# A change to a kernel

A Trainium2 kernel in raw Bass. Each change is traced through the code before it is run; then its result is given, and at the end why.

## The inputs

From the reference program:

~~~python
D_MODEL = 1024
BATCH = 1
SEQ = 512
DEPTH = 1
CHUNK = 64
SSD_HEADS = 8
SSD_HEAD_DIM = 64
SSD_WIDTH = SSD_HEADS * SSD_HEAD_DIM
SSD_GROUPS = 2
SSD_STATE = 128
CONV_WIDTH = 4
XBC_WIDTH = SSD_WIDTH + 2 * SSD_GROUPS * SSD_STATE
HGRN_HEADS = 4
HGRN_HEAD_DIM = 128
HGRN_WIDTH = HGRN_HEADS * HGRN_HEAD_DIM
HGRN_BLOCK = 32
MIX_WIDTH = SSD_WIDTH + HGRN_WIDTH
IN_WIDTH = SSD_WIDTH + XBC_WIDTH + SSD_HEADS + 4 * HGRN_WIDTH
N_EXPERT_GROUPS = 4
EXPERTS_PER_GROUP = 4
N_EXPERTS = N_EXPERT_GROUPS * EXPERTS_PER_GROUP
TOP_K = 2
EXPERT_DIM = 256
EPS = 1e-6
kernel_name = "hymba_ssd_hgrn2_hmoe_trunk"
_drawn_inputs = setup_inputs
def setup_inputs(seed: int = 0) -> dict:
    key = jax.random.key(seed)
    ks = jax.random.split(key, 24)
    f32 = jnp.float32
    nrm = lambda k, shp, sc: jax.random.normal(k, shp, f32) * sc
    dt0 = jnp.exp(jax.random.uniform(ks[5], (DEPTH, SSD_HEADS), f32, math.log(1e-3), math.log(1e-1)))
    return {
        "x": nrm(ks[0], (BATCH, SEQ, D_MODEL), 1.0),
        "norm_mix_w": 1.0 + nrm(ks[1], (DEPTH, D_MODEL), 0.02),
        "w_in": nrm(ks[2], (DEPTH, D_MODEL, IN_WIDTH), D_MODEL ** -0.5),
        "conv_w": nrm(ks[3], (DEPTH, CONV_WIDTH, XBC_WIDTH), CONV_WIDTH ** -0.5),
        "conv_b": nrm(ks[4], (DEPTH, XBC_WIDTH), 0.02),
        "dt_bias": dt0 + jnp.log(-jnp.expm1(-dt0)),
        "a_log": jnp.log(jax.random.uniform(ks[6], (DEPTH, SSD_HEADS), f32, 1.0, 16.0)),
        "d_skip": 1.0 + nrm(ks[7], (DEPTH, SSD_HEADS), 0.1),
        "ssd_norm_w": 1.0 + nrm(ks[8], (DEPTH, SSD_WIDTH), 0.02),
        "hgrn_lb_logits": nrm(ks[9], (DEPTH, HGRN_WIDTH), 0.1),
        "hgrn_norm_w": 1.0 + nrm(ks[10], (DEPTH, HGRN_WIDTH), 0.02),
        "w_out": nrm(ks[11], (DEPTH, MIX_WIDTH, D_MODEL), MIX_WIDTH ** -0.5),
        "norm_ffn_w": 1.0 + nrm(ks[12], (DEPTH, D_MODEL), 0.02),
        "router_group": nrm(ks[13], (DEPTH, D_MODEL, N_EXPERT_GROUPS), D_MODEL ** -0.5),
        "router_expert": nrm(ks[14], (DEPTH, D_MODEL, N_EXPERTS), D_MODEL ** -0.5),
        "w_gate": nrm(ks[15], (DEPTH, N_EXPERTS, D_MODEL, EXPERT_DIM), D_MODEL ** -0.5),
        "w_up": nrm(ks[16], (DEPTH, N_EXPERTS, D_MODEL, EXPERT_DIM), D_MODEL ** -0.5),
        "w_down": nrm(ks[17], (DEPTH, N_EXPERTS, EXPERT_DIM, D_MODEL), EXPERT_DIM ** -0.5),
        "final_norm_w": 1.0 + nrm(ks[18], (D_MODEL,), 0.02),
    }
def setup_inputs(seed=0):
    import zlib
    import numpy as np
    out = dict(_drawn_inputs(seed))
    spreads = {}
    factors = {'ssd_norm_w': 3.103, 'hgrn_norm_w': 3.097, 'norm_ffn_w': 2.897, 'final_norm_w': 2.906}
    for name, (base, spread) in spreads.items():
        noise = np.random.default_rng([zlib.crc32(name.encode()), seed]).standard_normal(out[name].shape)
        drawn = base * np.exp(spread * noise) if base else spread * noise
        out[name] = __import__('jax').numpy.asarray(drawn.astype(out[name].dtype))
    for name, factor in factors.items():
        out[name] = (out[name] * factor).astype(out[name].dtype)
    return out
~~~

## The kernel

This version passes the check below. Parts that the changes do not touch are left out, as marked.

~~~python
from contextlib import ExitStack
import concourse.bass as bass
from concourse import mybir
ALU = mybir.AluOpType
ACT = mybir.ActivationFunctionType
AX_X = mybir.AxisListType.X
F32 = mybir.dt.float32
F32R = mybir.dt.float32r
BF16 = mybir.dt.bfloat16
F16 = mybir.dt.float16
I32 = mybir.dt.int32
U32 = mybir.dt.uint32
P = 128
UNIT = 2048
EPS = 1e-6
BLK = 32
NEG = -1e30
NO_SLOT = 2048
LN_TERMS = (13, 11, 9, 7, 5, 3)
class Chain:
    def __init__(self, eng, sem):
        self.eng, self.sem, self.n = eng, sem, 0
    def mark(self, ins):
        self.n += 1
        ins.then_inc(self.sem, 1)
        return self.n
    def link(self, ins):
        self.mark(ins)
        self.eng.wait_ge(self.sem, self.n)
    def sync(self, n=None):
        self.eng.wait_ge(self.sem, self.n if n is None else n)
def trunk(nc, x, norm_mix_w, w_units, w_dt, conv_w, conv_b, dt_bias, a_log, d_skip, ssd_norm_w, hgrn_lb_logits,
          hgrn_norm_w, norm_ffn_w, w_cols, w_router, w_gate_up, w_down, final_norm_w, out):
    _, T, D = x.shape
    TT = T // P
    KD = D // P
    CONV = conv_w.shape[1]
    SH = dt_bias.shape[1]
    SW = ssd_norm_w.shape[1]
    XBC = conv_w.shape[2]
    SP = SW // SH
    HW = hgrn_norm_w.shape[1]
    HH = HW // P
    GS = 2
    HPG = SH // GS
    GW = SW // GS
    MT = (SW + HW) // P
    NE = w_gate_up.shape[0]
    G = w_router.shape[1] // KD - NE
    EG = NE // G
    FE = w_gate_up.shape[3] // KD
    assert T == 512 and D == 1024 and XBC == SW + 2 * GS * P and HPG * P == 512 and FE == 256
    UC = UNIT // KD
# ... lines 54 to 66 left out
    for kind, _ in units:
        groups += [(kind, {"f": "act", "i": "act", "x": "conv"}.get(kind, "dve"))] * 2
        unit_end.append(len(groups))
    def evacuated(g):
        who = groups[g][1]
        return who, sum(w == who for _, w in groups[:g + 1])
# ... lines 73 to 80 left out
    for n, (kind, _) in enumerate(units):
        unit_no.setdefault(kind, []).append(n)
    xgroup = [sum(groups[i][0] == "x" for i in range(g)) for g in range(len(groups))]
    U = unit_no
# ... lines 85 to 98 left out
    CONSTS = 6
    RAW = 3
    SPL = 2
    WSETS = 3
    HGB = 4
    HROW = D + 4
    NL = G + NE
    YB = 4
    with ExitStack() as ctx:
        def sb(name, shape, dt=F32):
            return ctx.enter_context(nc.sbuf_tensor(name, shape, dt))
        def sem(name):
            return ctx.enter_context(nc.semaphore(name))
# ... lines 112 to 116 left out
        bc = sb("bc", [P, D])
        Xf = sb("X", [P, HGB * HROW])
        X = Xf[:, 0:TT * D].rearrange("p (t n) -> p t n", t=TT)
# ... lines 120 to 122 left out
        ones = sb("ones", [P, P])
        upto = sb("upto", [P, P])
# ... lines 125 to 135 left out
        st = sb("st", [P, 6, 24])
# ... lines 137 to 146 left out
        def part(n):
            a = ofs[0]
            ofs[0] += n
            return arena[:, a:a + n]
        W = HH * P
# ... lines 152 to 166 left out
        S = part(W)
# ... lines 168 to 171 left out
        E = arena[:, conv0:conv0 + SH * P]
# ... lines 173 to 213 left out
        before = part(P // 2).bitcast(BF16)
# ... lines 215 to 219 left out
        early = [raw[:, 1, 0:D], raw[:, 1, D:2 * D], arena[:, 0:D], arena[:, D:2 * D]]
        late = [arena[:, a:a + D] for a in range(8 * D, 12 * D, D)]
        assert ofs[0] <= 22528
        wch, wcl = acth[:, 0:UNIT], actl[:, 0:UNIT]
        def down_high(e):
            return wh[:, 0, :] if e == NE - 1 else wch
        def down_low(e):
            return wl[:, 0, :] if e == NE - 1 else wcl
        gth = [acth[:, UNIT + b * D:UNIT + (b + 1) * D] for b in range(2)]
        gtl = [actl[:, UNIT + b * D:UNIT + (b + 1) * D] for b in range(2)]
        bank = [ctx.enter_context(nc.psum_tensor(f"bank{i}", [P, 512], F32)) for i in range(8)]
# ... lines 231 to 298 left out
        bc2_in = sem("bc2_in")
        bc3_in = sem("bc3_in")
        h2_st = sem("h2_st")
        rt_in = sem("rt_in")
# ... lines 303 to 336 left out
        gu_a = sem("gu_a")
        gu_b = sem("gu_b")
        sil_ok = sem("sil_ok")
        hid_ok = sem("hid_ok")
        hid_tr = sem("hid_tr")
        hh_ok = sem("hh_ok")
        hl_ok = sem("hl_ok")
        dn = sem("dn")
        y0_ok = sem("y0_ok")
        y1_ok = sem("y1_ok")
        next_ok = sem("next_ok")
        pool_tick = sem("pool_tick")
        res_ok = sem("res_ok")
        fsd_ok = sem("fsd_ok")
        fin_ok = sem("fin_ok")
        ra_in, rb_in, rc_in = ([sem(f"{n}{b}") for b in range(WSETS)] for n in ("ra_in", "rb_in", "rc_in"))
        gat_in = [sem(f"gat_in{j}") for j in range(HGB)]
        sca_out = [sem(f"sca_out{j}") for j in range(YB)]
        early_in = [sem(f"early_in{t}") for t in range(TT)]
        late_in = [sem(f"late_in{t}") for t in range(TT)]
        early_ok = sem("early_ok")
        six_v = sem("six_v")
        six_mm = sem("six_mm")
        six_ok = sem("six_ok")
        h2_dram = nc.dram_tensor("h2_dram", (T, HROW), F32, kind="Internal").ap()
        pairs_dram = nc.dram_tensor("pairs_dram", (2 * T, D), F32, kind="Internal").ap()
        AHEAD_DVE = ((gl_ok, 2), (hl_ok, 1), (hid_ok, 1))
        CAP = 112
        MOST = (T + CAP - 1) // CAP
        PERM = [(e % G) * EG + e // G for e in range(NE)]
        IN_SET = [(NE - w + WSETS - 1) // WSETS for w in range(WSETS)]
        PER_Y = NE // YB
        def later_rounds(eng, body):
            eng.wait_ge(routed, 1)
            n = eng.value_load(rounds[0:1, 0:1], min_val=1, max_val=MOST)
            with eng.If(n > 1):
                with eng.Fori(1, n) as r:
                    body(r, r * NE)
            return n
        def set_uses(r, e):
            return r * IN_SET[e % WSETS] + e // WSETS + 1
        def y_free(eng, r, e, first_round):
            if e >= YB or not first_round:
                eng.wait_ge(sca_out[e % YB], (r * PER_Y + e // YB) * 16)
        def wait_a(eng, r, blocks, half=0):
            eng.wait_ge(wla_ok, r * (2 * NE - 1) + 2 * blocks + half - (blocks >= 2))
        def front_src(u):
            kind, c = units[u]
            return w_units[((co if kind == "o" else 0) + c) // UC]
        def split_by(eng, u):
            if u in pool_units:
                eng.wait_ge(wlp_ok, pool_units.index(u) + 1)
            else:
                eng.wait_ge(wl_ok, u + 1 - sum(n < u for n in pool_units))
        block = ctx.enter_context(nc.Block())
        @block.sync
        def _(sp):
            for tt in range(TT):
                sp.dma_start(X[:, tt, :], x[0, tt * P:(tt + 1) * P, :]).then_inc(x_in[tt], 16)
                if tt == 1:
                    sp.dma_start(bc[:, :], norm_mix_w[0:1, :].broadcast_to([P, D])).then_inc(bc_in, 16)
            sp.dma_start(dtw[:, :], w_dt).then_inc(dtw_in, 16)
            sp.dma_start(raw[:, 0, :], front_src(0)).then_inc(raw_in[0], 16)
# ... lines 400 to 411 left out
            for u in range(1, n_front):
                if u == RAW:
                    sp.wait_ge(h_ok, TT)
                    sp.dma_start(bc[:, 0:SW], ssd_norm_w[0:1, :].broadcast_to([P, SW])).then_inc(mixw_in, 16)
                    sp.dma_start(bc[:, SW:SW + HW], hgrn_norm_w[0:1, :].broadcast_to([P, HW])).then_inc(mixw_in, 16)
                if u >= RAW:
                    split_by(sp, u - RAW)
# ... lines 419 to 421 left out
            sp.wait_ge(yg_ok, TT)
            sp.dma_start(bc[:, :], norm_ffn_w[0:1, :].broadcast_to([P, D])).then_inc(bc2_in, 16)
            sp.dma_start(wcol, w_cols[:, KD:2 * KD]).then_inc(rt_in, 16)
            sp.dma_start(rt[:, :, :].rearrange("p k n -> p (k n)"), w_router).then_inc(rt_in, 16)
            def load_a(e):
                sp.dma_start(raw_a[e % WSETS], w_gate_up[PERM[e], 0]).then_inc(ra_in[e % WSETS], 16)
            def load_b(e):
                sp.dma_start(raw_b[e % WSETS], w_gate_up[PERM[e], 1]).then_inc(rb_in[e % WSETS], 16)
            def load_c(e):
                sp.dma_start(raw_c[e % WSETS], w_down[PERM[e]]).then_inc(rc_in[e % WSETS], 16)
            def sp_round(r, base, first_round=False):
                for e in range(WSETS if first_round else 0, NE + 1):
                    held = base + e - WSETS + 1 if e >= WSETS else base
                    if e < NE:
                        if e == WSETS + 1:
                            sp.wait_ge(gu_a, base + 2)
                        else:
                            wait_a(sp, r, max(e - WSETS + 1, 0))
                        load_a(e)
                    if e - 1 >= (WSETS if first_round else 0):
                        before_c = base + e - WSETS if e > WSETS else base
                        sp.wait_ge(wlc_ok, before_c * 2)
                        load_c(e - 1)
                    if e < NE:
                        if e == 0:
                            sp.wait_ge(early_ok, r * TT)
                        else:
                            sp.wait_ge(wlb_ok, held * 2)
                        if first_round and e == WSETS:
                            sp.wait_ge(gat_in[0], 16)
                        load_b(e)
            def load_early(rows_done, first_round=False):
                for j in range(YB):
                    sp.wait_ge(sca_out[j], rows_done)
                if first_round:
                    wait_a(sp, 0, NE - 2)
                    sp.wait_ge(wlb_ok, (NE - 2) * 2)
                for tt in range(TT):
                    sp.dma_start(early[tt], pairs_dram[tt * P:(tt + 1) * P, :]).then_inc(early_in[tt], 16)
            def sp_later(r, base):
                sp_round(r, base)
                load_early(r * (16 * PER_Y) + 16 * PER_Y)
            load_c(0)
            split_by(sp, n_in + 1)
            load_a(0)
            load_b(1)
            load_c(1)
            split_by(sp, n_in + 2)
            load_a(1)
            load_a(2)
            split_by(sp, n_in + 3)
            load_b(0)
            load_b(2)
            load_c(2)
            sp_round(0, 0, True)
            sp.wait_ge(h2_ok, 2 * (n_front - n_in))
            sp.dma_start(bc[:, :], final_norm_w[None, :].broadcast_to([P, D])).then_inc(bc3_in, 16)
            load_early((PER_Y - 1) * 16, True)
            n = later_rounds(sp, sp_later)
            for j in range(YB):
                sp.wait_ge(sca_out[j], n * (16 * PER_Y))
            for tt in range(TT):
                sp.dma_start(late[tt], pairs_dram[T + tt * P:T + (tt + 1) * P, :]).then_inc(late_in[tt], 16)
            for tt in range(TT):
                sp.wait_ge(fin_ok, tt + 1)
                sp.dma_start(out[0, tt * P:(tt + 1) * P, :], late[tt]).then_inc(out_st, 16)
            sp.wait_ge(out_st, 16 * TT)
        @block.gpsimd
        def _(pool):
            ch = Chain(pool, pool_step)
            gp = nc.gpsimd
            gp.memset(eps[:, 0:1], EPS)
            gp.memset(eps[:, 1:2], 4 * EPS).then_inc(eps_ok, 1)
            gp.memset(ident[:, :], 0.0)
            gp.memset(identb[:, :], 0.0)
            gp.memset(ones[:, :], 1.0)
            gp.memset(upto[:, :], 1.0)
            gp.memset(negm[:, :], 0.0)
            gp.memset(reset[:, :, :], 1.0)
            ch.link(gp.memset(blockm[:, :], 1.0))
            for m in (ident, identb):
                gp.affine_select(out=m[:, :], in_=m[:, :], compare_op=ALU.not_equal, fill=1.0, base=0,
                                 pattern=[[-1, P]], channel_multiplier=1)
            gp.affine_select(out=upto[:, :], in_=upto[:, :], compare_op=ALU.is_ge, fill=0.0, base=0,
                             pattern=[[1, P]], channel_multiplier=-1)
            gp.affine_select(out=negm[:, :], in_=negm[:, :], compare_op=ALU.is_ge, fill=NEG, base=0,
# ... lines 508 to 515 left out
            gp.memset(reset[:, 1, :].rearrange("p (n c) -> p n c", c=P)[:, :, 0:1], 0.0).then_inc(const_ok, 1)
            pool.wait_ge(dtw_h, 1)
            gp.tensor_tensor(dtwl[:, :], dtw[:, :], dtwh[:, :].bitcast(F32), ALU.subtract).then_inc(dtw_l, 1)
            def split_unit(u):
                pool.wait_ge(wh_ok, u + 1)
                gp.tensor_tensor(wl[:, u % SPL, :], raw[:, u % RAW, :], wh[:, u % SPL, :].bitcast(F32),
                                 ALU.subtract).then_inc(wlp_ok, 1)
            def weigh_gate(n, j):
                pool.wait_ge(ev_dve, evacuated(unit_end[U["g"][n]] - 2 + j)[1])
                c, t2 = slice(n * UC, (n + 1) * UC), slice(2 * j, 2 * j + 2)
                gp.tensor_tensor(sg[:, t2, c], sg[:, t2, c],
                                 bc[:, SW + n * UC:SW + (n + 1) * UC].unsqueeze(1).broadcast_to([P, 2, UC]),
                                 ALU.mult).then_inc(gw_ok, 1)
            for u in range(SPL):
                split_unit(u)
            pool.wait_ge(mixw_in, 32)
            weigh_gate(0, 0)
            weigh_gate(0, 1)
            weigh_gate(1, 0)
            split_unit(n_in + 1)
            weigh_gate(1, 1)
            pool.wait_ge(yg_ok, TT)
            gp.memset(onesb, 1.0)
            gp.memset(before, 1.0)
# ... lines 540 to 554 left out
            def gather(base, e, first_round):
                j = e % HGB
                if e >= HGB:
                    pool.wait_ge(hid_ok, base + e - HGB + 2)
                elif first_round:
                    pool.wait_ge(tab_ok, 1)
                else:
                    pool.wait_ge(hid_ok, base + 1)
                pool.sem_inc(pool_tick, 1)
                gp.indirect_dma_start(hg[j][0:CAP, :], None, h2_dram,
                                      bass.IndirectOffsetOnAxis(ap=gix[0:CAP, PERM[e]:PERM[e] + 1], axis=0),
                                      bounds_check=T - 1, oob_is_err=False).then_inc(gat_in[j], 16)
            def split_a(step, e):
                b = e % WSETS
                for h in range(2):
                    if e == 1 and h == 1:
                        continue
                    c = slice(h * UNIT // 2, (h + 1) * UNIT // 2)
                    pool.wait_ge(wha_ok, step * 2 + (h + 1))
                    gp.tensor_tensor(wl[:, 0, c], raw_a[b][:, c], wh[:, 0, c].bitcast(F32),
                                     ALU.subtract).then_inc(wla_ok, 1)
            def scatter(r, base, e):
                j = e % YB
                pool.wait_ge(y0_ok, base + e + 2)
                pool.wait_ge(y1_ok, base + e + 2)
                if e == 0:
                    pool.wait_ge(six_ok, r + 1)
                pool.sem_inc(pool_tick, 1)
                gp.indirect_dma_start(pairs_dram, bass.IndirectOffsetOnAxis(ap=six[0:CAP, PERM[e]:PERM[e] + 1], axis=0),
                                      ysb[j][0:CAP, :], None, bounds_check=2 * T - 1, oob_is_err=False)\
                    .then_inc(sca_out[j], 16)
            def pool_round(r, base, first_round=False):
                if not first_round:
                    pool.wait_ge(tab_ok, r + 1)
                for e in range(HGB):
                    gather(base, e, first_round)
                    if e == 0:
                        pool.sem_inc(asked, 1)
                if not first_round:
                    split_a(base, 0)
                split_a(base + 1, 1)
                for e in range(NE):
                    if e + 2 < NE:
                        split_a(base + e + 2, e + 2)
                    if e + HGB < NE:
                        gather(base, e + HGB, first_round)
                    scatter(r, base, e)
            split_a(0, 0)
            pool.wait_ge(h2_st, 16 * (n_front - n_in + 1))
            gp.memset(Xf[:, :].rearrange("p (j n) -> p j n", j=HGB)[:, :, D:HROW], 0.0).then_inc(zero_ok, 1)
            pool.wait_ge(zero_ok, 1)
            pool_round(0, 0, True)
            later_rounds(pool, pool_round)
        def conv_at(jj):
            return cvx[:, jj % 2, :] if jj < 4 else bct[:, jj - 4, :]
        def h4(ap):
            return ap.rearrange("p (m s c) -> p m s c", s=2, c=BLK)
        @block.scalar
        def _(act):
            sc = nc.scalar
            ch = Chain(act, act_step)
            n_tr = [0]
            def round_unit(u):
                act.wait_ge(raw_in[u % RAW], 16 * (u // RAW + 1))
                if u >= SPL:
                    act.wait_ge(grp, unit_end[u - SPL])
                sc.activation(wh[:, u % SPL, :], raw[:, u % RAW, :], ACT.Copy).then_inc(wh_ok, 1)
            def root(dst, sums, scale, e=0):
                return sc.activation(dst, sums, ACT.Sqrt, scale=scale, bias=eps[:, e:e + 1])
            def round_turned(done, tt, banks=None):
                for i in (2 * tt, 2 * tt + 1):
                    act.wait_ge(tr_ok, done + i + 1)
                    half = i % 2
                    src = bank[i if banks is None else banks[half]]
                    dst = acth[:, :].rearrange("p (k t) -> p k t", k=KD)[:, 4 * half:4 * half + 4, tt * P:(tt + 1) * P]
                    sc.activation(dst, src[:, :].rearrange("p (k t) -> p k t", k=4), ACT.Copy).then_inc(ah_ok, 1)
            act.wait_ge(eps_ok, 1)
            root(hidh[:, 0:1], eps[:, 0:1], 1.0)
            for tt in range(TT):
                act.wait_ge(x_in[tt], 16)
                ch.link(sc.activation(arena[:, tt * D:(tt + 1) * D], X[:, tt, :], ACT.Square,
                                      accum_out=st[:, 0, tt:tt + 1]))
                root(st[:, 2, tt:tt + 1], st[:, 0, tt:tt + 1], 1.0 / D).then_inc(std_ok, 1)
                if tt >= 2:
                    round_turned(0, tt - 2)
# ... lines 640 to 647 left out
            for what, n in order:
# ... lines 649 to 752 left out
                elif what == "roots":
                    act.wait_ge(hg_ev, TT)
                    root(st[:, 5, 0:16], st[:, 3, 0:16], 4.0 / P, 1)
                    root(st[:, 5, 16:16 + 3 * GS], st[:, 3, 16:16 + 3 * GS], 1.0 / GW, 1).then_inc(std_ok, 1)
                elif what == "turn":
                    if n == 0:
                        root(hidh[:, 0:1], eps[:, 0:1], 1.0)
                    round_turned(2 * TT, n, turn_banks[n])
            root(st[:, 5, 16 + 3 * GS:24], st[:, 3, 16 + 3 * GS:24], 1.0 / GW, 1).then_inc(std_ok, 1)
            round_turned(2 * TT, 2, turn_banks[2])
            round_turned(2 * TT, 3, turn_banks[3])
            def squares(s):
                u, tp = halves_out[s]
                act.wait_ge(ev_dve, evacuated(n_in_groups + s)[1])
                c = slice(units[u][1], units[u][1] + UC)
                for tt in (2 * tp, 2 * tp + 1):
                    n = (u - n_in) * TT + tt
                    last = sc.activation(sqs[:, n * UC:(n + 1) * UC], xres[:, tt, c], ACT.Square,
                                         accum_out=ss[:, tt, u - n_in:u - n_in + 1])
                return last
            def turned_high(s):
                for n in (2 * s, 2 * s + 1):
                    act.wait_ge(tk_ok, n + 1)
                    if n >= 2:
                        act.wait_ge(rk_ok, n - 1)
                    sc.activation(turnh[n % 2], bank[2 + n % 4][:, 0:UC], ACT.Copy).then_inc(tkh_ok, 1)
            def store_rows(u):
                act.wait_ge(h2_ok, unit_end[u] - n_in_groups)
                c = slice(units[u][1], units[u][1] + UC)
                act.dma_start(h2_dram[:, c].rearrange("(t p) n -> p t n", p=P), X[:, :, c]).then_inc(h2_st, 16)
            def halves(which):
                return [slice(h * UNIT // 2, (h + 1) * UNIT // 2) for h in which]
            def round_a(r, e, which=(0, 1)):
                act.wait_ge(ra_in[e % WSETS], set_uses(r, e) * 16)
                for c in halves(which):
                    sc.activation(wh[:, 0, c], raw_a[e % WSETS][:, c], ACT.Copy).then_inc(wha_ok, 1)
            def round_b(r, e):
                act.wait_ge(rb_in[e % WSETS], set_uses(r, e) * 16)
                for c in halves((0, 1)):
                    sc.activation(wh[:, 1, c], raw_b[e % WSETS][:, c], ACT.Copy).then_inc(whb_ok, 1)
            def round_c(r, base, e):
                if e == NE - 1:
                    act.wait_ge(gu_a, base + NE)
                else:
                    act.wait_ge(dn, (base + e) * 2 + 2)
                act.wait_ge(rc_in[e % WSETS], set_uses(r, e) * 16)
                for c in halves((0, 1)):
                    sc.activation(down_high(e)[:, c], raw_c[e % WSETS][:, c], ACT.Copy).then_inc(whc_ok, 1)
# ... lines 801 to 817 left out
            act.wait_ge(rs_ok, 1)
            root(st[:, 5, 0:TT], st[:, 0, 0:TT], 1.0 / D).then_inc(std_ok, 1)
            store_rows(n_front - 1)
            act.wait_ge(rs_ok, 2)
# ... lines 822 to 830 left out
            def round_tokens(step, b):
                for h in range(2):
                    act.wait_ge(g_tr, step * 2 + (h + 1))
                    sc.activation(gth[b][:, h * 512:(h + 1) * 512], bank[2 + h][:, :], ACT.Copy).then_inc(gh_ok, 1)
            def silu(step, e):
                act.wait_ge(gu_b, step + 1)
                sc.activation(sil, bank[e % 2][:, 0:FE], ACT.Silu,
                              scale=hg[e % HGB][:, D:D + 1]).then_inc(sil_ok, 1)
# ... lines 839 to 881 left out
            for tt in range(TT):
                act.wait_ge(res_ok, tt + 1)
                ch.link(sc.activation(X[:, tt, :], late[tt], ACT.Square, accum_out=st[:, 0, tt:tt + 1]))
                root(st[:, 5, tt:tt + 1], st[:, 0, tt:tt + 1], 1.0 / D).then_inc(fsd_ok, 1)
        @block.vector
        def _(dve):
            ve = nc.vector
            ch = Chain(dve, dve_step)
            def rest_turned(done, tt, banks=None):
                for i in (2 * tt, 2 * tt + 1):
                    dve.wait_ge(ah_ok, done + i + 1)
                    half = i % 2
                    src = bank[i if banks is None else banks[half]]
                    ks = slice(4 * half, 4 * half + 4)
                    dst = actl[:, :].rearrange("p (k t) -> p k t", k=KD)[:, ks, tt * P:(tt + 1) * P]
                    hi = acth[:, :].rearrange("p (k t) -> p k t", k=KD)[:, ks, tt * P:(tt + 1) * P].bitcast(F32)
                    ve.tensor_tensor(dst, src[:, :].rearrange("p (k t) -> p k t", k=4), hi,
                                     ALU.subtract).then_inc(al_ok, 1)
            def split_unit(u):
                dve.wait_ge(wh_ok, u + 1)
                ve.tensor_tensor(wl[:, u % SPL, :], raw[:, u % RAW, :], wh[:, u % SPL, :].bitcast(F32),
                                 ALU.subtract).then_inc(wl_ok, 1)
            def hg_normed(tt):
                for hd in range(HH):
                    c = slice(SW + hd * P, SW + (hd + 1) * P)
                    ve.scalar_tensor_tensor(X[:, tt, c], X[:, tt, c], st[:, 1, tt * HH + hd:tt * HH + hd + 1],
                                            sg[:, tt, hd * P:(hd + 1) * P], ALU.mult, ALU.mult)
            def ssd_normed(tt):
                for gr in range(GS):
                    c = slice(gr * GW, (gr + 1) * GW)
                    ins = ve.scalar_tensor_tensor(X[:, tt, c], X[:, tt, c],
                                                  st[:, 1, 16 + tt * GS + gr:17 + tt * GS + gr],
                                                  bc[:, c], ALU.mult, ALU.mult)
                ins.then_inc(yg_ok, 1)
# ... lines 916 to 929 left out
            for what, n in order:
# ... lines 931 to 1023 left out
                elif what == "hg_decays":
# ... lines 1025 to 1033 left out
                    NB = W // BLK
# ... lines 1035 to 1151 left out
            def turned_low(s):
                for n in (2 * s, 2 * s + 1):
                    dve.wait_ge(tkh_ok, n + 1)
                    ve.tensor_tensor(turnl[n % 2], bank[2 + n % 4][:, 0:UC], turnh[n % 2].bitcast(F32),
                                     ALU.subtract).then_inc(tkl_ok, 1)
            def add_residual(s):
                u, tp = halves_out[s]
                c, t2 = slice(units[u][1], units[u][1] + UC), slice(2 * tp, 2 * tp + 2)
                dve.wait_ge(grp, n_in_groups + s + 1)
                ve.tensor_tensor(xres[:, t2, c], bank[s % 2][:, :].rearrange("p (t n) -> p t n", t=2),
                                 xres[:, t2, c], ALU.add).then_inc(ev_dve, 1)
            def weigh_rows(s):
                u, tp = halves_out[s]
                c, t2 = slice(units[u][1], units[u][1] + UC), slice(2 * tp, 2 * tp + 2)
                dve.wait_ge(ev_dve, evacuated(n_in_groups + s)[1])
                ve.tensor_tensor(X[:, t2, c], xres[:, t2, c],
                                 bc[:, c].unsqueeze(1).broadcast_to([P, 2, UC]), ALU.mult).then_inc(h2_ok, 1)
            dve.wait_ge(xres_in, 16)
            add_residual(0)
# ... lines 1171 to 1195 left out
            dve.wait_ge(sq_ok, 1)
            ve.tensor_reduce(st[:, 0, 0:TT], ss, AX_X, ALU.add).then_inc(rs_ok, 1)
            weigh_rows(len(halves_out) - 1)
            dve.wait_ge(std_ok, TT + 3)
            ve.reciprocal(rs[:, :, 0], st[:, 5, 0:TT]).then_inc(rs_ok, 1)
            dve.wait_ge(lg_mm, 1)
            dve.wait_ge(rs_ok, 2)
            ch.link(ve.tensor_tensor(lg, bank[2][:, 0:TT * NL].rearrange("p (t n) -> p t n", t=TT),
                                     rs[:, :, 0:1].broadcast_to([P, TT, NL]), ALU.mult))
            def first_max(scores, top, hot, eq, w, wm, n):
                four = [P, TT, n, EG]
                ch.link(ve.tensor_reduce(top, scores, AX_X, ALU.max))
                ch.link(ve.tensor_tensor(eq, scores, top.unsqueeze(3).broadcast_to(four), ALU.is_equal))
                ch.link(ve.tensor_tensor(w, eq, prio.unsqueeze(1).unsqueeze(1).broadcast_to(four), ALU.mult))
                ch.link(ve.tensor_reduce(wm, w, AX_X, ALU.max))
                ch.link(ve.tensor_tensor(hot, w, wm.unsqueeze(3).broadcast_to(four), ALU.is_equal))
            def scratch(a, n, m=1):
                return ysb[1][:, a:a + TT * n * m].rearrange("p (t n j) -> p t n j", t=TT, n=n)
# ... lines 1214 to 1238 left out
            def find_all():
                for c in range(2):
                    ve.tensor_tensor(onehot[:, c], iota1.unsqueeze(1).broadcast_to([P, TT, P]),
                                     slot[:, c].unsqueeze(2).broadcast_to([P, TT, P]),
                                     ALU.is_equal).then_inc(tab_q, 1)
            def tables(r):
                dve.wait_ge(tab_mm, r + 1)
                ve.tensor_scalar(gix, bank[7][:, 0:NE], float(NO_SLOT), None, ALU.add).then_inc(tab_ok, 1)
            def targets(r):
                dve.wait_ge(six_mm, r + 1)
                ve.tensor_scalar(six, bank[7][:, NE:2 * NE], float(NO_SLOT), None, ALU.add).then_inc(six_ok, 1)
# ... lines 1250 to 1269 left out
            def rest_tokens(step, b):
                for h in range(2):
                    c = slice(h * 512, (h + 1) * 512)
                    dve.wait_ge(gh_ok, step * 2 + (h + 1))
                    ve.tensor_tensor(gtl[b][:, c], bank[2 + h][:, :], gth[b][:, c].bitcast(F32),
                                     ALU.subtract).then_inc(gl_ok, 1)
            def split_b(step, e, h):
                c = slice(h * UNIT // 2, (h + 1) * UNIT // 2)
                dve.wait_ge(whb_ok, step * 2 + (h + 1))
                ve.tensor_tensor(wl[:, 1, c], raw_b[e % WSETS][:, c], wh[:, 1, c].bitcast(F32),
                                 ALU.subtract).then_inc(wlb_ok, 1)
            def split_c(step, e, h):
                c = slice(h * UNIT // 2, (h + 1) * UNIT // 2)
                dve.wait_ge(whc_ok, step * 2 + (h + 1))
                ve.tensor_tensor(down_low(e)[:, c], raw_c[e % WSETS][:, c], down_high(e)[:, c].bitcast(F32),
                                 ALU.subtract).then_inc(wlc_ok, 1)
            def hidden(step, e):
                dve.wait_ge(sil_ok, step + 1)
                ve.scalar_tensor_tensor(hid, bank[e % 2][:, FE:2 * FE], hg[e % HGB][:, D:D + 1], sil, ALU.mult,
                                        ALU.mult).then_inc(hid_ok, 1)
# ... lines 1290 to 1306 left out
            def dve_round(r, base, first_round=False):
# ... lines 1308 to 1321 left out
                rest_tokens(base, 0)
                rest_tokens(base + 1, 1)
                c = slice(UNIT // 2, UNIT)
                dve.wait_ge(wha_ok, (base + 1) * 2 + 2)
                ve.tensor_tensor(wl[:, 0, c], raw_a[1][:, c], wh[:, 0, c].bitcast(F32), ALU.subtract).then_inc(wl1_ok, 1)
                if first_round:
                    targets(0)
                hidden(base, 0)
                split_b(base + 1, 1, 0)
                split_b(base + 1, 1, 1)
                for e in range(NE):
                    dve_expert(r, base, e, first_round)
                if first_round:
                    gates()
                for tt in range(TT):
                    dve.wait_ge(early_in[tt], r * 16 + 16)
                    ve.scalar_tensor_tensor(early[tt], early[tt], r1[:, 10, tt:tt + 1], xres[:, tt, :], ALU.mult,
                                            ALU.add).then_inc(early_ok, 1)
            def gates():
                dve.wait_ge(ge_ok, 1)
                ch.link(ve.tensor_reduce(r1[:, 6], r4[:, 1], AX_X, ALU.add))
                dve.wait_ge(e2_ok, 1)
                ch.link(ve.tensor_scalar(r1[:, 7], r1[:, 4], 1.0, None, ALU.add))
                ch.link(ve.tensor_tensor(r1[:, 7], r1[:, 7], r1[:, 6], ALU.mult))
                ch.link(ve.reciprocal(r1[:, 8], r1[:, 7]))
                ch.link(ve.tensor_tensor(r1[:, 9], r1[:, 8], r1[:, 4], ALU.mult))
                ch.link(ve.tensor_scalar(r1[:, 12], r1[:, 3], -1.0, 1.0, ALU.mult, ALU.add))
                ve.tensor_tensor(r1[:, 13:15], r1[:, 8:10], r1[:, 12:13].broadcast_to([P, 2, TT]), ALU.mult)
                ch.link(ve.tensor_tensor(r1[:, 15:17], r1[:, 8:10], r1[:, 3:4].broadcast_to([P, 2, TT]), ALU.mult))
                ve.tensor_tensor(r1[:, 10], r1[:, 13], r1[:, 16], ALU.add)
                ch.link(ve.tensor_tensor(r1[:, 11], r1[:, 14], r1[:, 15], ALU.add))
            for freed, n in AHEAD_DVE:
                dve.sem_inc(freed, n)
            dve_round(0, 0, True)
            n = later_rounds(dve, dve_round)
            dve.wait_ge(early_ok, n * TT)
            dve.wait_ge(bc3_in, 16)
            def add_late(tt):
                dve.wait_ge(late_in[tt], 16)
                ve.scalar_tensor_tensor(late[tt], late[tt], r1[:, 11, tt:tt + 1], early[tt], ALU.mult,
                                        ALU.add).then_inc(res_ok, 1)
            def final_norm(tt):
                dve.wait_ge(fsd_ok, tt + 1)
                ch.link(ve.reciprocal(st[:, 1, tt:tt + 1], st[:, 5, tt:tt + 1]))
                ve.scalar_tensor_tensor(late[tt], late[tt], st[:, 1, tt:tt + 1], bc[:, :], ALU.mult,
                                        ALU.mult).then_inc(fin_ok, 1)
            add_late(0)
            for tt in range(1, TT):
                add_late(tt)
                final_norm(tt - 1)
            final_norm(TT - 1)
        @block.tensor
        def _(pe):
            te = nc.tensor
            ak = acth[:, :].rearrange("p (k t) -> p k t", k=KD)
            al = actl[:, :].rearrange("p (k t) -> p k t", k=KD)
            def keep_warm(n):
                for _ in range(n):
                    te.matmul(bank[1][:, 0:P], ones[:, :], upto[:, :], start=True, stop=True)
            pe.wait_ge(const_ok, 1)
            for tt in range(TT):
                pe.wait_ge(h_ok, tt + 1)
                for half in range(2):
                    for k in range(4):
                        ins = te.transpose(bank[2 * tt + half][:, k * P:(k + 1) * P],
                                           X[:, tt, (4 * half + k) * P:(4 * half + k + 1) * P], ident[:, :])
                    ins.then_inc(tr_ok, 1)
            pe.wait_ge(al_ok, 2 * TT)
            def products(acc_ap, terms):
                n = len(terms)
                for j, (a, b) in enumerate(terms):
                    ins = te.matmul(acc_ap, a, b, start=(j == 0), stop=(j == n - 1))
                return ins
            def turn_mixed(tt):
                pe.wait_ge(yg_ok, tt + 1)
                for half in range(2):
                    for k in range(4):
                        ins = te.transpose(bank[turn_banks[tt][half]][:, k * P:(k + 1) * P],
                                           X[:, tt, (4 * half + k) * P:(4 * half + k + 1) * P], ident[:, :])
                    ins.then_inc(tr_ok, 1)
            def unit(u, g, parts=(0, 1)):
# ... lines 1403 to 1406 left out
                for j in parts:
# ... lines 1408 to 1427 left out
                    g += 1
                return g
            def constant_columns():
                pe.wait_ge(const_in, 16 * CONSTS)
                te.transpose(bank[2][:, 0:44], rows[0:44, :], ident[0:44, 0:44]).then_inc(cols_t, 1)
            g = 0
            scored = turned = 0
            for what, n in order:
# ... lines 1436 to 1452 left out
                elif what == "cum":
                    pe.wait_ge(dA_ok, 1)
                    te.matmul(bank[7][:, 64:96], upto[:, :], sm[:, 1, :], start=True, stop=True)
                    te.matmul(bank[7][:, 96:128], ones[:, :], sm[:, 1, :], start=True, stop=True).then_inc(cum_mm, 1)
                elif what == "hg_scores":
                    i = n
# ... lines 1459 to 1515 left out
                elif what == "ssd_scores":
# ... lines 1517 to 1532 left out
                    for gr in range(GS):
                        t = slice(i * P, (i + 1) * P)
                        ins = te.matmul(bank[2][:, gr * P:(gr + 1) * P], bct[:, gr, t], bct[:, GS + gr, t], start=True,
                                        stop=True)
                    ins.then_inc(ss_mm, 1)
                elif what == "ssd_out":
# ... lines 1539 to 1544 left out
                    for hd in range(SH):
                        ins = te.matmul(bank[5][:, hd * SP:(hd + 1) * SP], E[:, hd * P:(hd + 1) * P],
                                  xdt[:, hd * SP:(hd + 1) * SP], start=True, stop=True)
                    if i >= 1:
                        pe.wait_ge(hs_ok, i)
                    for gr in range(GS if i else 0):
                        t = slice(i * P, (i + 1) * P)
                        ins = te.matmul(bank[6][:, gr * GW:(gr + 1) * GW], bct[:, GS + gr, t],
                                        hs[:, gr * GW:(gr + 1) * GW], start=True, stop=True)
                    ins.then_inc(ss_y, 1)
                    for gr in range(GS if i + 1 < TT else 0):
                        ins = te.matmul(bank[7][:, gr * GW:(gr + 1) * GW], btok[:, i, gr * P:(gr + 1) * P],
                                        xw[:, gr * GW:(gr + 1) * GW], start=True, stop=True)
                    if i + 1 < TT:
                        ins.then_inc(ss_h, 1)
            def turn_rows(s):
                u, tp = halves_out[s]
                pe.wait_ge(ev_dve, evacuated(n_in_groups + s)[1])
                for n in (2 * s, 2 * s + 1):
                    k = 2 * (u - n_in) + n % 2
                    if n >= 4:
                        pe.wait_ge(tkl_ok, n - 3)
                    for h in range(2):
                        ins = te.transpose(bank[2 + n % 4][:, h * P:(h + 1) * P],
                                           xres[:, 2 * tp + h, k * P:(k + 1) * P], ident[:, :])
                    ins.then_inc(tk_ok, 1)
            def route(s):
                u, tp = halves_out[s]
                for n in (2 * s, 2 * s + 1):
                    k = 2 * (u - n_in) + n % 2
                    pe.wait_ge(tkh_ok, n + 1)
                    te.matmul(bank[6 + tp][0:2 * NL, 0:UC], rth[:, k, :], turnh[n % 2], start=(k == 0), stop=False)
                    pe.wait_ge(tkl_ok, n + 1)
                    ins = te.matmul(bank[6 + tp][0:2 * NL, 0:UC], rth[:, k, :], turnl[n % 2], start=False,
                                    stop=(k == KD - 1))
                    ins.then_inc(rk_ok, 1)
# ... lines 1581 to 1607 left out
            pe.wait_ge(ss_ev, TT)
            pe.wait_ge(al_ok, 2 * TT + 4)
            turn_mixed(3)
            pe.wait_ge(al_ok, 2 * TT + 6)
            turn_rows(0)
            for s in range(2, len(halves_out)):
                out_half(s)
            pe.sem_inc(dn, 2)
            turn_rows(len(halves_out) - 1)
            route(len(halves_out) - 1)
            pe.wait_ge(lg_c, 2)
            for tt in range(TT):
                ins = te.matmul(bank[2][:, tt * NL:(tt + 1) * NL], lgf[:, tt * P:(tt + 1) * P], sel[0:2 * NL, :],
                                start=True, stop=True)
            ins.then_inc(lg_mm, 1)
            keep_warm(8)
            pe.wait_ge(m_ok, 1)
            for tt in range(TT + 1):
                dst = bank[6][:, tt * NE:(tt + 1) * NE]
                for t2 in range(tt):
                    ins = te.matmul(dst, onesb, mb[:, t2, :], start=(t2 == 0), stop=(tt == TT and t2 == TT - 1))
                if tt < TT:
                    te.matmul(dst, before, mb[:, tt, :], start=(tt == 0), stop=True)
            ins.then_inc(pos_mm, 1)
            keep_warm(6)
            def find_all(r):
                for c in range(2):
                    pe.wait_ge(tab_q, r * 2 + c + 1)
                    for tt in range(TT):
                        ins = te.matmul(bank[7][:, 0:NE], onehot[:, c, tt, :], vals[:, c, tt],
                                        start=(c == 0 and tt == 0), stop=(c == 1 and tt == TT - 1))
                ins.then_inc(tab_mm, 1)
            def find_targets(r):
                pe.wait_ge(six_v, 1)
                pe.wait_ge(tab_ok, r + 1)
                for c in range(2):
                    for tt in range(TT):
                        ins = te.matmul(bank[7][:, NE:2 * NE], onehot[:, c, tt, :], vals6[:, c, tt],
                                        start=(c == 0 and tt == 0), stop=(c == 1 and tt == TT - 1))
                ins.then_inc(six_mm, 1)
            def turn_tokens(r, base, e):
                step, j = base + e, e % HGB
                pe.wait_ge(gat_in[j], (r * (NE // HGB) + e // HGB + 1) * 16)
                pe.wait_ge(gl_ok, step * 2 + 2)
                for half in range(2):
                    for k in range(4):
                        ins = te.transpose(bank[2 + half][:, k * P:(k + 1) * P],
                                           hg[j][:, (4 * half + k) * P:(4 * half + k + 1) * P], ident[:, :])
                    ins.then_inc(g_tr, 1)
            def gate_up(b, slot, ks, first, last):
                kh = KD // 2
                uh = wh[:, slot, :].rearrange("p (k n) -> p k n", k=kh)
                ul = wl[:, slot, :].rearrange("p (k n) -> p k n", k=kh)
                for k in ks:
                    kt = slot * kh + k
                    ah, al_ = gth[b][:, kt * P:(kt + 1) * P], gtl[b][:, kt * P:(kt + 1) * P]
                    te.matmul(bank[b][:, :], ah, uh[:, k, :], start=(first and k == 0), stop=False)
                    te.matmul(bank[b][:, :], ah, ul[:, k, :], start=False, stop=False)
                    ins = te.matmul(bank[b][:, :], al_, uh[:, k, :], start=False, stop=(last and k == kh - 1))
                return ins
            def gate_up_a(r, step, e, b):
                pe.wait_ge(gl_ok, step * 2 + 3)
                pe.wait_ge(hid_ok, step)
                wait_a(pe, r, e, 1)
                gate_up(b, 0, (0, 1), True, False)
                if e == 1:
                    pe.wait_ge(wl1_ok, r + 1)
                else:
                    wait_a(pe, r, e + 1)
                gate_up(b, 0, (2, 3), False, False).then_inc(gu_a, 1)
            def gate_up_b(step, b):
                pe.wait_ge(gl_ok, step * 2 + 4)
                pe.wait_ge(wlb_ok, step * 2 + 2)
                gate_up(b, 1, range(4), False, True).then_inc(gu_b, 1)
            def pe_expert(r, base, e):
                step, b = base + e, e % 2
# ... lines 1684 to 1692 left out
                if e + 1 < NE:
                    gate_up_b(step + 1, 1 - b)
                pe.wait_ge(hl_ok, step + 2)
                pe.wait_ge(wlc_ok, step * 2 + 2)
                c3h = down_high(e).rearrange("p (k n) -> p k n", k=2)
                c3l = down_low(e).rearrange("p (k n) -> p k n", k=2)
                for h in range(2):
                    pe.wait_ge(y0_ok if h == 0 else y1_ok, step + 1)
                    terms = []
                    for k in range(2):
                        c, n = slice(k * P, (k + 1) * P), slice(h * 512, (h + 1) * 512)
                        terms += [(hidh[:, c], c3h[:, k, n]), (hidh[:, c], c3l[:, k, n]), (hidl[:, c], c3h[:, k, n])]
                    products(bank[5 + h][:, :], terms).then_inc(dn, 1)
            def pe_round(r, base):
                find_all(r)
                keep_warm(8)
                find_targets(r)
                keep_warm(4)
                turn_tokens(r, base, 0)
                keep_warm(4)
                gate_up_a(r, base, 0, 0)
                turn_tokens(r, base, 1)
                gate_up_b(base, 0)
                for e in range(NE):
                    pe_expert(r, base, e)
            pe_round(0, 0)
            later_rounds(pe, pe_round)
_SENT = ["x", "norm_mix_w", "w_units", "w_dt", "conv_w", "conv_b", "dt_bias", "a_log", "d_skip", "ssd_norm_w",
         "hgrn_lb_logits", "hgrn_norm_w", "norm_ffn_w", "w_cols", "w_router", "w_gate_up", "w_down",
         "final_norm_w"]
def kernel(**inputs):
    import numpy as np
    import concourse.bacc as bacc
    from concourse.bass_utils import run_bass_kernel_spmd
    sent = {name: np.asarray(a) for name, a in inputs.items()}
# ... lines 1728 to 1739 left out
    ne, _, fe2 = both.shape
# ... lines 1741 to 1745 left out
    for name in _SENT:
        a = np.ascontiguousarray(sent[name])
        arrays[f"in_{name}_dram"] = a
        args.append(nc.dram_tensor(f"in_{name}_dram", a.shape, mybir.dt.from_np(a.dtype), kind="ExternalInput").ap())
    shape = np.shape(inputs["x"])
    args.append(nc.dram_tensor("out_0_dram", shape, F32, kind="ExternalOutput").ap())
    trunk(nc, *args)
    r = run_bass_kernel_spmd(nc, [arrays], core_ids=[0])
    return r.results[0]["out_0_dram"]
~~~

## The check

Each version is built for the chip and then run in the instruction-level simulator with its race detector on. The run must end, and the outputs must be finite and agree with the reference within bounds. A version can fail by a data race, a semaphore race, a deadlock, NaN or inf, wrong values, a read of memory that it has not written, or a refusal by the build. The simulator fills memory that was never written with NaN and refuses most reads of bytes that still belong to an earlier tile.

## Change 1, to the kernel above

~~~diff
--- before.py
+++ after.py
@@ -349,11 +349,12 @@
         res_ok = sem("res_ok")
         fsd_ok = sem("fsd_ok")
         fin_ok = sem("fin_ok")
+        finp_ok = sem("finp_ok")
+        inv_ok = sem("inv_ok")
         ra_in, rb_in, rc_in = ([sem(f"{n}{b}") for b in range(WSETS)] for n in ("ra_in", "rb_in", "rc_in"))
         gat_in = [sem(f"gat_in{j}") for j in range(HGB)]
         sca_out = [sem(f"sca_out{j}") for j in range(YB)]
-        early_in = [sem(f"early_in{t}") for t in range(TT)]
-        late_in = [sem(f"late_in{t}") for t in range(TT)]
+        rows_in = [sem(f"rows_in{t}") for t in range(TT)]
         early_ok = sem("early_ok")
         six_v = sem("six_v")
         six_mm = sem("six_mm")
@@ -457,7 +458,7 @@
                     wait_a(sp, 0, NE - 2)
                     sp.wait_ge(wlb_ok, (NE - 2) * 2)
                 for tt in range(TT):
-                    sp.dma_start(early[tt], pairs_dram[tt * P:(tt + 1) * P, :]).then_inc(early_in[tt], 16)
+                    sp.dma_start(early[tt], pairs_dram[tt * P:(tt + 1) * P, :]).then_inc(rows_in[tt], 16)
             def sp_later(r, base):
                 sp_round(r, base)
                 load_early(r * (16 * PER_Y) + 16 * PER_Y)
@@ -481,9 +482,9 @@
             for j in range(YB):
                 sp.wait_ge(sca_out[j], n * (16 * PER_Y))
             for tt in range(TT):
-                sp.dma_start(late[tt], pairs_dram[T + tt * P:T + (tt + 1) * P, :]).then_inc(late_in[tt], 16)
+                sp.dma_start(late[tt], pairs_dram[T + tt * P:T + (tt + 1) * P, :]).then_inc(rows_in[tt], 16)
             for tt in range(TT):
-                sp.wait_ge(fin_ok, tt + 1)
+                sp.wait_ge(finp_ok if tt in (0, 2) else fin_ok, tt // 2 + 1)
                 sp.dma_start(out[0, tt * P:(tt + 1) * P, :], late[tt]).then_inc(out_st, 16)
             sp.wait_ge(out_st, 16 * TT)
         @block.gpsimd
@@ -605,6 +606,11 @@
             pool.wait_ge(zero_ok, 1)
             pool_round(0, 0, True)
             later_rounds(pool, pool_round)
+            pool.wait_ge(bc3_in, 16)
+            for n, tt in enumerate((0, 2)):
+                pool.wait_ge(inv_ok, n + 1)
+                gp.scalar_tensor_tensor(late[tt], late[tt], st[:, 1, tt:tt + 1], bc[:, :], ALU.mult,
+                                        ALU.mult).then_inc(finp_ok, 1)
         def conv_at(jj):
             return cvx[:, jj % 2, :] if jj < 4 else bct[:, jj - 4, :]
         def h4(ap):
@@ -1334,7 +1340,7 @@
                 if first_round:
                     gates()
                 for tt in range(TT):
-                    dve.wait_ge(early_in[tt], r * 16 + 16)
+                    dve.wait_ge(rows_in[tt], r * 16 + 16)
                     ve.scalar_tensor_tensor(early[tt], early[tt], r1[:, 10, tt:tt + 1], xres[:, tt, :], ALU.mult,
                                             ALU.add).then_inc(early_ok, 1)
             def gates():
@@ -1357,11 +1363,14 @@
             dve.wait_ge(early_ok, n * TT)
             dve.wait_ge(bc3_in, 16)
             def add_late(tt):
-                dve.wait_ge(late_in[tt], 16)
+                dve.wait_ge(rows_in[tt], n * 16 + 16)
                 ve.scalar_tensor_tensor(late[tt], late[tt], r1[:, 11, tt:tt + 1], early[tt], ALU.mult,
                                         ALU.add).then_inc(res_ok, 1)
             def final_norm(tt):
                 dve.wait_ge(fsd_ok, tt + 1)
+                if tt in (0, 2):
+                    ve.reciprocal(st[:, 1, tt:tt + 1], st[:, 5, tt:tt + 1]).then_inc(inv_ok, 1)
+                    return
                 ch.link(ve.reciprocal(st[:, 1, tt:tt + 1], st[:, 5, tt:tt + 1]))
                 ve.scalar_tensor_tensor(late[tt], late[tt], st[:, 1, tt:tt + 1], bc[:, :], ALU.mult,
                                         ALU.mult).then_inc(fin_ok, 1)
~~~

### Trace

1. The diff, in order.
   - Semaphores: `finp_ok` and `inv_ok` are added. The four `early_in` and four `late_in` become four `rows_in`.
   - `load_early` on SP increments `rows_in[tt]`.
   - The late loads on SP also increment `rows_in[tt]`. The output loop waits on `finp_ok` for tiles 0 and 2, on `fin_ok` for 1 and 3, at `tt // 2 + 1`.
   - Pool gains a tail: wait `bc3_in`, then for tiles 0 and 2 wait `inv_ok` and do a `scalar_tensor_tensor` on `late[tt]` with `st[:, 1, tt]` and `bc`.
   - The vector early loop waits on `rows_in[tt]` at `r * 16 + 16`.
   - `add_late` waits on `rows_in[tt]` at `n * 16 + 16`. `final_norm` for tiles 0 and 2 stops after the reciprocal and increments `inv_ok`.

2. Semaphore count: eight names go and six come, so the total falls by two. The Trainium skill's overview gives 256 semaphores per NeuronCore, and this hunk cannot push toward that limit.

3. The output waits. Tile 0 waits `finp_ok` 1, tile 1 `fin_ok` 1, tile 2 `finp_ok` 2, tile 3 `fin_ok` 2. `final_norm` increments `fin_ok` only for tiles 1 and 3, in that order. Pool increments `finp_ok` for 0 and then 2. Is `finp_ok` 1 certain to mean tile 0? Only the tile 0 instruction can bring it from 0 to 1, since the second increment comes from the following instruction on the same FIFO engine, gated by `inv_ok` 2. The counts agree with the tiles.

4. Pool's operands. Could Pool read `late[0]` before it is summed? `add_late(0)` increments `res_ok`; ACT waits `res_ok` at `tt + 1`, squares `late[tt]` through `ch.link`, and the root increments `fsd_ok`. Vector waits `fsd_ok` at `tt + 1` before the reciprocal, whose completion gives `inv_ok`. Both the sum and ACT's read of `late[0]` are therefore finished when Pool writes it. `st[:, 1, 0]` is written by that same reciprocal. `bc` holds `final_norm_w` after `pool.wait_ge(bc3_in, 16)`, and only one DMA increments `bc3_in`. Tile 2 repeats this with `inv_ok` 2. All operands lie in SBUF, so the PSUM prohibition on GpSimd is not touched. The Trainium skill does not list `scalar_tensor_tensor` for GpSimd, so its acceptance there is not settled by a page; nothing printed refuses it.

5. Neighbours on the vector engine. With `ch.link` gone for tiles 0 and 2, does a later instruction read the unlinked reciprocal? The order is `add_late(0)`, `add_late(1)`, `final_norm(0)`, `add_late(2)`, `final_norm(1)`, `add_late(3)`, `final_norm(2)`, `final_norm(3)`. `final_norm(1)` uses `st[:, 1, 1]` with its own link, `final_norm(3)` uses column 3. No vector instruction reads columns 0 or 2, so the dropped link costs nothing.

6. Does this tail deadlock? Pool reaches it after its scatters and later rounds; vector's tail needs `late` rows, whose loads wait only on scatters; `bc3_in` is loaded by SP after `sp_round(0, 0, True)`. Pool waits for `inv_ok`, and nothing in vector's tail waits on `finp_ok`. No cycle shows.

7. The value `n` in `add_late`. `n = later_rounds(dve, dve_round)` is assigned before the function is called, and `dve.wait_ge(early_ok, n * TT)` already uses it in an expression. For one round the threshold is 32; for two it is 48. Early loads provide 16 per round and the late load 16 more, so the total of 16n + 16 means every load on that semaphore has landed. The late wait is sound.

8. The early wait is the weaker one. With n = 1, vector waits `rows_in[0] >= 16` before reading `early[0]`. Two DMAs now increment `rows_in[0]`: the early load into `early[0]` and the late load into `late[0]`. Is the late load held back until the early one has completed, or until vector has passed its wait? Lines SP executes between them:
   - `load_early((PER_Y - 1) * 16, True)`, with PER_Y = 4, waits `sca_out[j]` 48, some weight waits, then issues four loads.
   - `later_rounds`: `routed` is long set; with n = 1 the body is skipped.
   - `sp.wait_ge(sca_out[j], n * (16 * PER_Y))`, that is 64.
   - The late loads.
   None of these waits on `rows_in` or on `early_ok`. The one `early_ok` wait, `sp.wait_ge(early_ok, r * TT)`, sits in `sp_round` at e = 0; in the first round the loop starts at e = WSETS, so it is not issued.

9. Could `sca_out` 64 carry the order instead? It needs scatters 12 to 15, each waiting `y0_ok` and `y1_ok` at `base + e + 2`. Vector's printed program runs all `dve_expert` calls before its early waits, and after those waits the printed loop increments only `early_ok`. Pool's `scatter` waits on nothing of `rows_in` or `early_ok`. The bodies of `dve_expert` and `act_round` are left out, but the printed order puts the experts ahead of the early consumption. So the last scatter can finish with the early loads still in flight, or with vector not yet past its wait.

10. Does one issuing queue help? The Trainium skill's DMA page says that completion is not FIFO per issuing engine, and that two DMAs in flight sharing one semaphore can let a wait pass before the first has landed, as its increments are filled from the second. Here `rows_in[0] >= 16` can be met by any mixture: for instance 8 increments from the early load and 8 from the late one. Vector would then read `early[0]` partly unloaded. In the kernel before the change each wait had its own semaphore, so no mixture existed.

11. Rounds beyond the first: `sp_round(r)` at e = 0 waits `early_ok` r * TT, which orders one round's early loads after the previous round's consumption. Only the last early load against the late load is left open, for all four tiles and whatever n is.

12. Weighing. The Pool work, output counts and late threshold hold. The shared `rows_in[tt]` leaves the early wait meetable by two unordered DMAs, in every build of this program, so a race detector should report it even where timing delivers early rows first. The unordered read of `early[tt]` is the same fault seen as data, but the ambiguous wait comes first. The forecast is a semaphore race on `rows_in`.

Verdict before the run: it fails with a semaphore race (chance of passing: 13 in 100).

### Result

The version was refused by the build.

~~~text
ValueError: I-1151: Engine Pool is invalid for TensorScalarPtr instruction. Must be DVE. A scalar_tensor_tensor runs only on the Vector engine (DVE), and the compiler refuses the program. Use nc.vector.scalar_tensor_tensor
  line 1761, in kernel: trunk(nc, *args)
  line 490, in trunk: @block.gpsimd
  line 612, in _: gp.scalar_tensor_tensor(late[tt], late[tt], st[:, 1, tt:tt + 1], bc[:, :], ALU.mult,
~~~

## Trying a fix

The build refuses line 612, the new `gp.scalar_tensor_tensor` in Pool's tail: the message lets this TensorScalarPtr instruction, I-1151, run only on DVE. Step 4 left that point open. The operands and their order are not the fault. A repair that keeps the multiply on Pool has to supply the same two products in instructions Pool accepts; moving them back to Vector would undo the change. `gp.tensor_tensor` with a broadcast operand is already used in `weigh_gate`, and the second product needs a wait on the first, through `ch.link`.

The refusal hid the fault of steps 8 to 10: at n = 1, `rows_in[tt] >= 16` can mix early and late increments. SP must wait `early_ok` at `n * TT` before the late loads, which keeps the shared semaphores.

~~~diff
--- before.py
+++ after.py
@@ -482,4 +482,5 @@
             for j in range(YB):
                 sp.wait_ge(sca_out[j], n * (16 * PER_Y))
+            sp.wait_ge(early_ok, n * TT)
             for tt in range(TT):
                 sp.dma_start(late[tt], pairs_dram[T + tt * P:T + (tt + 1) * P, :]).then_inc(rows_in[tt], 16)
@@ -610,6 +611,6 @@
             for n, tt in enumerate((0, 2)):
                 pool.wait_ge(inv_ok, n + 1)
-                gp.scalar_tensor_tensor(late[tt], late[tt], st[:, 1, tt:tt + 1], bc[:, :], ALU.mult,
-                                        ALU.mult).then_inc(finp_ok, 1)
+                ch.link(gp.tensor_tensor(late[tt], late[tt], st[:, 1, tt:tt + 1].broadcast_to([P, D]), ALU.mult))
+                gp.tensor_tensor(late[tt], late[tt], bc[:, :], ALU.mult).then_inc(finp_ok, 1)
         def conv_at(jj):
             return cvx[:, jj % 2, :] if jj < 4 else bct[:, jj - 4, :]
~~~

Pool now issues only `tensor_tensor`, in the old multiplication order, and `finp_ok` still marks the finished tile. The link's count is static, since `pool_round` and its helpers never use `ch`. Each late increment of `rows_in[tt]` now follows Vector's early wait through `early_ok`. Vector raises `early_ok` without needing late rows, so no cycle appears. What remains is a possible refusal of the `[P, 1]` broadcast or a hidden use of `pool_step`; both look unlikely. Chance of passing: 88 in 100.

The patched version passed the check.

The patched version passed; it was not run on a chip. The run confirms that the build accepts Pool's two `tensor_tensor` products and that their result agrees with the reference. The patch cures the refusal and keeps the multiply on Pool. The `early_ok` wait was not tested alone, so no run proves its need. It keeps every late load behind all of the last round's early sums. The plan's word "must" is too strict: an order per tile would do, and so would an SP wait on `rows_in[tt]` for `n * 16` before each late load, which puts the late increments after those that Vector's early wait counts.

## Why change 1 failed

The engine and the instruction kind alone decide, by the message's rule: a `scalar_tensor_tensor` is an instruction for the Vector engine. Where the operands lie plays no part. Before the change, `final_norm` issued this multiply for all four tiles through `ve`.

The traceback shows the refusal while `trunk` traces the `@block.gpsimd` body, so no schedule was simulated and no semaphore examined.

On a chip. The build refuses this version, so no program exists and nothing reaches a chip.

The trace in hindsight. Step 4 met the deciding point and let it go with the words "nothing printed refuses it". A missing prohibition was taken as leave. The printed code gave a warning: every other `scalar_tensor_tensor` shown is issued through `ve`, while Pool's printed compute is `memset`, `affine_select` and `tensor_tensor`. That is no proof, but it made the new pair of engine and instruction the riskiest item.

Steps 8 to 10 name a second fault, the shared `rows_in[tt]`. The reasoning holds on the printed lines: the late increments were ordered neither after Vector's early wait nor after the increments it counted. Whether the check would report it was not run, because the patched version orders the late loads behind `early_ok`.

Step 12 is wrong where it counts the Pool work among the parts that hold and forecasts a semaphore race: the build refuses the Pool instruction, and the build precedes the race detector.

To carry over. When a change moves an instruction to another engine, check first that this engine accepts that instruction kind: here the message limits `scalar_tensor_tensor` to the Vector engine. Rank such a doubt ahead of any race, because the build comes before the run.
